# A change to a kernel

A Trainium2 kernel in Tile for eight cores. Each change is traced through the code before it is run; then its result is given, and at the end why.

## The inputs

From the reference program:

~~~python
D_MODEL = 1024
BATCH = 1
SEQ = 1024
DEPTH = 1
CHUNK = 64
Q_BLOCK = 128
HEAD_DIM_RWKV = 64
RWKV_DIM = D_MODEL // 2
RWKV_HEADS = RWKV_DIM // HEAD_DIM_RWKV
DECAY_LORA = 64
ICLR_LORA = 64
GATE_LORA = 160
GN_EPS = 64e-5
MLA_HEADS = D_MODEL // 128
Q_LORA = 384
KV_LORA = 256
QK_NOPE = 64
QK_ROPE = 32
V_HEAD = 64
QK_HEAD = QK_NOPE + QK_ROPE
ROPE_THETA = 10000.0
D_FF = 2752
LN_EPS = 1e-5
RMS_EPS = 1e-6
ALPHA = (2.0 * DEPTH) ** 0.25
BETA = (8.0 * DEPTH) ** -0.25
SHIFT_COLS = 3 * RWKV_DIM + DECAY_LORA + ICLR_LORA + GATE_LORA
MLA_COLS = Q_LORA + KV_LORA + QK_ROPE
IN_COLS = SHIFT_COLS + MLA_COLS + 2 * D_MODEL
kernel_name = "hybrid_rwkv7_mla_macaron_deepnorm"
_first_inputs = setup_float32
~~~

The reference program's inputs, by name, type and shape, before any split over the cores:

~~~text
x: bfloat16 [1, 1024, 1024]
ffn1_w1: bfloat16 [1, 1024, 2752]
ffn1_w3: bfloat16 [1, 1024, 2752]
ffn1_w2: bfloat16 [1, 2752, 1024]
ln1_g: bfloat16 [1, 1024]
ln1_b: bfloat16 [1, 1024]
w_in: bfloat16 [1, 1024, 4544]
mu_shift: bfloat16 [1, 1824]
w0: bfloat16 [1, 512]
w_decay_up: bfloat16 [1, 64, 512]
a0: bfloat16 [1, 512]
w_iclr_up: bfloat16 [1, 64, 512]
w_gate_up: bfloat16 [1, 160, 512]
k_k: bfloat16 [1, 512]
k_a: bfloat16 [1, 512]
r_k: bfloat16 [1, 8, 64]
gn_g: bfloat16 [1, 512]
gn_b: bfloat16 [1, 512]
q_norm_g: bfloat16 [1, 384]
w_q_up: bfloat16 [1, 384, 768]
kv_norm_g: bfloat16 [1, 256]
w_kv_up: bfloat16 [1, 256, 1024]
w_up_rwkv: bfloat16 [1, 512, 1024]
w_up_mla: bfloat16 [1, 512, 1024]
w_o: bfloat16 [1, 1024, 1024]
ln2_g: bfloat16 [1, 1024]
ln2_b: bfloat16 [1, 1024]
ffn2_w1: bfloat16 [1, 1024, 2752]
ffn2_w3: bfloat16 [1, 1024, 2752]
ffn2_w2: bfloat16 [1, 2752, 1024]
ln3_g: bfloat16 [1, 1024]
ln3_b: bfloat16 [1, 1024]
~~~

## The kernel

This version passes the check below. Parts that the changes do not touch are left out, as marked.

~~~python
import numpy as np
import ml_dtypes
import concourse.bass as bass
from concourse import mybir
from concourse.replica_groups import get_hbm_peer
from concourse.libnrt import PhysicalAddress, logical_to_physical_core_id, get_dma_mask_from_physical
BF = mybir.dt.bfloat16
F32 = mybir.dt.float32
AF = mybir.ActivationFunctionType
OP = mybir.AluOpType
AX = mybir.AxisListType
POOL = mybir.EngineType.Pool
# ... lines 13 to 30 left out
def _consts():
# ... lines 32 to 36 left out
    def put(name, a):
        a = np.asarray(a, np.float32)
        cols[name] = (sum(p.shape[1] for p in parts), a.shape[1])
        parts.append(a)
# ... lines 41 to 46 left out
    put("zero", np.zeros((n, n)))
# ... lines 48 to 72 left out
def kernel(tc, ins, outs):
    nc = tc.nc
    V, S, T, P = nc.vector, nc.scalar, nc.tensor, nc.gpsimd
# ... lines 76 to 84 left out
    with (
        tc.sbuf_pool(name="sb", bufs=1) as sb,
        tc.sbuf_pool(name="wp", bufs=WBUFS) as wp,
        tc.sbuf_pool(name="wk", bufs=2) as wk,
        tc.psum_pool(name="ps", bufs=4) as pp,
    ):
# ... lines 91 to 98 left out
        def dma(out, in_):
# ... lines 100 to 103 left out
            if gate[1]:
                if len(loads) >= gate[1]:
                    after(d, loads[-gate[1]], mybir.DependencyClass.Sync)
                loads.append(d)
# ... lines 108 to 113 left out
        def psum(dt=F32, n=512):
            return pp.tile([128, n], dt, name="psA", tag="a", bufs=3)
        def psm(dt=F32, n=512):
            return pp.tile([128, n], dt, name="psM", tag="m", bufs=2)
        def pst_(dt=F32, n=512):
            return pp.tile([128, n], dt, name="psT", tag="t", bufs=2)
        def psg(dt=F32, n=512):
            return pp.tile([128, n], dt, name="psG", tag="g", bufs=1)
        def flat(t):
            return t[:].rearrange("p j t -> p (j t)")
# ... lines 124 to 127 left out
        S.dma_start(out=ident_t[:], in_=id_d[:, :])
        nc.sync.dma_start(out=xp[:], in_=I["x"][bass.ds(128 - par_ * 128, 128), :])
        ident = ident_t[:]
# ... lines 131 to 133 left out
        for c in range(2):
# ... lines 135 to 137 left out
            f1.append((a, b, 256))
        for c0, c1 in ((512, 1024), (1024, FH)):
            f1.append((chunk(w1[:, :, c0:c1], 8, c1 - c0), chunk(w3[:, :, c0:c1], 8, c1 - c0), c1 - c0))
        cst = sb.tile([128, cst_np.shape[1]], BF, name="cst")
        nc.sync.dma_start(out=cst[:], in_=cst_d[:, :])
        def C(name):
            a, w = ccol[name]
            return cst[:, a:a + w]
# ... lines 146 to 148 left out
        P.dma_start(out=prow[0:14, :], in_=mu[0:1792].rearrange("(r f) -> r f", f=128))
        P.dma_start(out=prow[14:15, 0:32], in_=mu[1792:1824].rearrange("(r f) -> r f", r=1))
# ... lines 151 to 162 left out
        P.dma_start(out=ind4[:], in_=ind_d[:, :])
        P.dma_start(out=brow[:, 0, :], in_=I["w0"].rearrange("(r f) -> r f", r=4))
        P.dma_start(out=brow[:, 1, :], in_=I["a0"].rearrange("(r f) -> r f", r=4))
        ctab = sb.tile([128, 40], F32, name="ctab")
        P.dma_start(out=ctab[:], in_=core_d[bass.ds(pid_p, 1), :, :].rearrange("o p f -> (o p) f"))
        w2c = []
        for c in range(2):
            w2c.append(chunk(I["ffn1_w2"][c * 512:(c + 1) * 512, :].rearrange("(j p) d -> p j d", p=128), 4, D))
# ... lines 171 to 173 left out
        w2c.append(t[:].rearrange("p (k f) -> p k f", k=4))
# ... lines 175 to 182 left out
        wA = chunk(win[:, :, MLA0:MLA0 + 512], 8, 512)
        s2 = slot()
        wB = load(s2, 0, win[:, :, MLA0 + 512:MLA0 + 672], 8, 160)
        wqu = load(s2, 1280, I["w_q_up"].rearrange("(k p) f -> p k f", p=128), 3, 768)
        wrkv = {}
        wrkv["k"] = chunk(win[:, :, 512:1024], 8, 512)
        def rsqrt(out, in_, w, eps):
            t = wk.tile([128, 8], F32, name="rs_t")
            V.tensor_scalar(t[:, 0:w], in_, 1.0, eps, OP.mult, OP.add)
            P.tensor_tensor(out, t[:, 0:w], nh1[:].to_broadcast([128, w]), OP.pow)
        epsg = sb.tile([128, 1], F32, name="epsg")
# ... lines 194 to 199 stand in the diff
            st = wk.tile([128, 2, 6], F32, name="ln_st")
            for c in range(2):
                fill(c, slice(c * 512, (c + 1) * 512))
                V.bn_stats(st[:, c, :], u[:, c * 512:(c + 1) * 512])
            ag = wk.tile([128, 2], F32, name="ln_ag")
            V.bn_aggr(ag[:], st[:].rearrange("p a b -> p (a b)"))
            rs = wk.tile([128, 1], F32, name="ln_rs")
            rsqrt(rs[:], ag[:, 1:2], 1, eps)
            sls = [slice(c * 256, (c + 1) * 256) for c in range(4)]
            for c in (0, 3, 1, 2):
                V.scalar_tensor_tensor(u[:, sls[c]], u[:, sls[c]], ag[:, 0:1], lnp[n + "g"][:, sls[c]], OP.subtract, OP.mult)
            for c in (0, 3, 1, 2):
                if c == 3:
                    S.activation(u[:, sls[c]], u[:, sls[c]], AF.Identity, scale=rs[:])
                    P.tensor_tensor(out[:, sls[c]], u[:, sls[c]], lnp[n + "b"][:, sls[c]], OP.add)
                else:
                    V.scalar_tensor_tensor(out[:, sls[c]], u[:, sls[c]], rs[:], lnp[n + "b"][:, sls[c]], OP.mult, OP.add)
# ... lines 217 to 219 left out
        for i, src in enumerate((xo, xp)):
            pt = pst_(BF, 1024)
            for k in range(8):
                T.transpose(pt[:, k * 128:(k + 1) * 128], src[:, k * 128:(k + 1) * 128], ident)
            (V.tensor_copy if i == 0 else S.copy)(xT[:, :, i * 128:(i + 1) * 128], pt[:].rearrange("p (k t) -> p k t", k=8))
        hT = sb.tile([128, 11, 256], BF, name="ffn1_hT", tag="t7")
        j0 = 0
        for a, b, nco in f1:
            for c0 in range(0, nco, 256):
                nw = min(256, nco - c0)
                pa, pb = pst_(), psum()
# ... lines 231 to 237 left out
                si = wk.tile([128, 512], F32, name="ffn_si", tag="si", bufs=3)
                S.activation(si[0:m, 0:n * 256], pa[0:m, 0:n * 256], AF.Silu)
                V.tensor_tensor(hT[0:m, j0:j0 + n, :].rearrange("p j t -> p (j t)"), si[0:m, 0:n * 256],
                                pb[0:m, 0:n * 256], OP.mult)
                j0 += n
        def ffn1_out(t0, last=True):
            po = [psm(), psm()] if last else [psum(), psum()]
# ... lines 245 to 252 left out
        S.copy(pbf[:, 0:512], pq[0][:])
# ... lines 254 to 263 left out
        pst = psum(BF, 1024)
        T.transpose(pst[:, 0:64], prow[:], ident[0:64, 0:64])
# ... lines 266 to 270 left out
        V.tensor_scalar(omu[:], prm[:, 0:15], -1.0, 1.0, OP.mult, OP.add)
# ... lines 272 to 274 left out
        V.tensor_scalar(der[:, 4:8], prm[:, ka0:ka0 + 4], -0.5, 1.0, OP.mult, OP.add)
        rmask = sb.tile([128, 4, 128], BF, name="rmask", tag="tk")
        P.memset(rmask[:], 1.0)
        P.memset(rmask[:, :, 0:1], 0.0)
        for h in range(2):
            T.matmul(po[h][:], lhsT=ident, rhs=prx[:, h * 512:(h + 1) * 512], start=False, stop=True)
        u = sb.tile([128, D], F32, name="u")
        u_first = []
        def fill1(c, sl):
            u_first.append(V.scalar_tensor_tensor(u[:, sl], po[c][:], 0.5 / ALPHA, xo[:, sl], OP.mult, OP.add))
        h1 = sb.tile([128, D], F32, name="h1")
# ... lines 286 to 291 stand in the diff
        layer_norm(u, "ln1", 1e-5 / ALPHA ** 2, h1, fill1, tail)
        gate[0] = u_first[0]
        s1 = slot()
        wC = load(s1, 0, win[:, :, 1536:1824], 8, 288)
        wdec, wicl = s1[:, 2304:2816], s1[:, 2816:3328]
        dma(wdec[0:64, :], I["w_decay_up"])
        dma(wicl[64:128, :], I["w_iclr_up"])
        P.memset(wdec[64:128, :], 0.0)
        P.memset(wicl[0:64, :], 0.0)
        wrkv["v"] = chunk(win[:, :, 1024:1536], 8, 512)
        for c in (0, 3, 1, 2):
            sl = slice(c * 256, (c + 1) * 256)
            (P if c == 3 else V).tensor_tensor(h1l[:, sl], h1[:, sl], h1b[:, sl], OP.subtract)
        pth = [psm(BF, 512), psm(BF, 512)]
        ptl = pst_(BF, 1024)
# ... lines 307 to 319 stand in the diff
            cc.remote_dma_broadcast_einops(halos[:], halo[:], remote_sem=recv, repeat="R p f -> S p R f")
            cc.wait_inc(recv, 16, acquire=[halos[:]])
        hsel = sb.tile([128, 8, 8], F32, name="hsel")
        V.tensor_tensor(hsel[:], halos[:], ctab[:, 32:40].unsqueeze(2).to_broadcast([128, 8, 8]), OP.mult)
        hs1 = sb.tile([128, 8], F32, name="hs1")
        V.tensor_reduce(hs1[:], hsel[:].rearrange("p r k -> p k r"), AX.X, OP.add)
        have_halo = V.tensor_copy(hT1[:, :, 0], hs1[:])
        gate[:] = [have_halo, 1]
        wrkv["r"] = chunk(win[:, :, 0:512], 8, 512)
        s3 = slot()
        wkvu = load(s3, 0, I["w_kv_up"].rearrange("(k p) f -> p k f", p=128), 2, D)
# ... lines 331 to 340 left out
        def proj(w, c0, m, dst):
            for k in range(8):
                T.matmul(dst, lhsT=w[:, k, c0:c0 + m], rhs=hT1[:, k, :], start=(k == 0), stop=(k == 7))
        def shift_a(src, m, mrow):
            t = wk.tile([128, 128], F32, name="sh_t", bufs=2)
            S.activation(t[0:m, :], src[:, 1:129], AF.Identity, scale=omu[0:m, mrow:mrow + 1])
            return t
        def shift(dst, src, m, mrow):
            t = shift_a(src, m, mrow)
            V.scalar_tensor_tensor(dst, src[:, 0:128], prm[0:m, mrow:mrow + 1], t[0:m, :], OP.mult, OP.add)
        def ft(name, dt=F32):
            if name in ("gT", "bg", "RB", "eN"):
                return sb.tile([128, 4, 128], dt, name=name)
            if dt is BF:
                return sb.tile([128, 4, 128], dt, name="b_" + name, tag="b1", bufs=11)
            return sb.tile([128, 4, 128], dt, name="f_" + name, tag="f2", bufs=4)
        def bc(name):
            r, n = prm_rows[name]
            return prm[:, r:r + n].unsqueeze(2).to_broadcast([128, n, 128])
        def proj2(n, jj):
            pr = psm()
            for j in range(2):
                proj(wrkv[n], (2 * jj + j) * 128, 128, pr[:, j * 129:(j + 1) * 129])
            return pr
        def shift2(t, pr, jj, row):
            ts = [shift_a(pr[:, j * 129:(j + 1) * 129], 128, row + 2 * jj + j) for j in range(2)]
            for j in range(2):
                V.scalar_tensor_tensor(t[:, 2 * jj + j, :], pr[:, j * 129:j * 129 + 128],
                                       prm[:, row + 2 * jj + j:row + 2 * jj + j + 1], ts[j][:], OP.mult, OP.add)
# ... lines 370 to 374 left out
        def drain(g):
            for _ in g:
                pass
        idb = ident.unsqueeze(1).to_broadcast([128, 4, 128])
# ... lines 379 to 385 left out
        Cz = sb.tile([128, 4, 2, 128], BF, name="Cz")
# ... lines 387 to 389 left out
        for z in (Cz, Rz):
# ... lines 391 to 393 left out
        with tc.manual_schedule(engines={E.PE, E.DVE, E.Activation, E.Pool}):
            latf = sb.tile([128, 5, 128], BF, name="lath", tag="g0")
            latl = sb.tile([128, 5, 128], BF, name="latl", tag="g1")
            lsq = sb.tile([128, 5, 128], BF, name="lsq", tag="g2")
            plA, plB = pst_(), pst_()
            pl = [plA[:, j * 128:(j + 1) * 128] for j in range(4)] + [plB[:, 0:128]]
            def lat(s, src, js):
                for j in js:
                    w, c = (wA, j * 128) if j < 4 else (wB, 0)
                    for k in range(8):
                        T.matmul(pl[j], lhsT=w[:, k, c:c + 128], rhs=src[:, k, :], start=False, stop=False, skip_group_check=True)
                if 4 in js:
# ... lines 406 to 412 stand in the diff
            pw, pa_ = psum(), psum()
            for p, b in ((pw, 0), (pa_, 1)):
                T.matmul(p[:], lhsT=brow[:, b, :], rhs=ind4[:], start=True, stop=False)
            pc = psum()
            proj(wC, 0, 128, pc[:, 0:129])
            shift(lo[:, 0, :], pc[:, 0:129], 128, 12)
            S.activation(lob[0:64, 0, :], lo[0:64, 0, :], AF.Tanh)
            V.tensor_copy(lob[64:128, 0, :], lo[64:128, 0, :])
            kf = ft("p_k", BF)
            pk0 = proj2("k", 0)
# ... lines 423 to 426 left out
            lw, ta = ft("lw"), ft("ta", BF)
            shift2(kf, pk0, 0, 4)
            S.activation(flat(lw), pw[:], AF.Tanh, scale=0.5)
            pk1 = proj2("k", 1)
            S.activation(flat(ta), pa_[:], AF.Tanh, scale=0.5)
            S.preload_act_table_set("natural_log_exp_and_others")
            V.tensor_scalar(flat(lw), flat(lw), 1.0, None, OP.add)
            Lc = ft("Lc")
            V.tensor_tensor_scan(flat(Lc), flat(rmask), flat(lw), 0.0, OP.mult, OP.add)
            shift2(kf, pk1, 1, 4)
            kk, ksq = ft("kk"), ft("ksq", BF)
            V.tensor_tensor(kk[:], kf[:], bc("k_k"), OP.mult)
            S.activation(eL[:, :, 1:129], Lc[:], AF.Exp, scale=-0.5 * EM05)
            eN = ft("eN")
            S.activation(eN[:], Lc[:], AF.Exp, scale=0.5 * EM05)
# ... lines 442 to 461 stand in the diff
            bh = ft("bh", BF)
            V.scalar_tensor_tensor(flat(bh), flat(kk), 0.5, flat(rn), OP.mult, OP.mult)
            fk, kh = ft("fk", BF), ft("kh", BF)
            V.scalar_tensor_tensor(flat(fk), flat(ta), -1.0, flat(kfh), OP.add, OP.mult)
            P.tensor_tensor(flat(fk), flat(fk), flat(kf), OP.add)
            P.tensor_tensor(flat(kh), flat(fk), flat(eN), OP.mult)
            ng0 = prm_rows["q_norm_g"][0]
            rms = sb.tile([128, 2], F32, name="rms")
            rst = sb.tile([128, 2], F32, name="rst")
            qpe = sb.tile([128, 9, 32], F32, name="qpe", tag="g3")
            def latf_out(j):
                S.activation(latf[:, j, :], pl[j], AF.Identity, scale=prm[:, ng0 + j:ng0 + j + 1])
            for j in range(4):
                latf_out(j)
            AA = sb.tile([128, 2, 8, 128], BF, name="AA", tag="u")
            ATc, ALc = AA[:, 0], AA[:, 1]
# ... lines 478 to 480 left out
            def heads(p, lh, z, g, swap=False):
                for i in range(4):
                    h = 4 * g + i
                    a, b = lh[:, h // 2, :], z[:, h // 2, h % 2, :]
                    T.matmul(p[:, i * 128:(i + 1) * 128], lhsT=b if swap else a, rhs=a if swap else b, start=True, stop=True)
            def masked(dst, p, mask, g):
                V.tensor_tensor(dst[:, 4 * g:4 * g + 4, :], p[:].rearrange("p (h t) -> p h t", h=4),
                                C(mask).unsqueeze(1).to_broadcast([128, 4, 128]), OP.mult)
            def masked_slow(dst, p, mask, g):
                dv = dst[:, 4 * g:4 * g + 4, :]
                S.copy(dv, p[:].rearrange("p (h t) -> p h t", h=4))
                P.tensor_tensor(dv, dv, C(mask).unsqueeze(1).to_broadcast([128, 4, 128]), OP.mult)
            def unmasked(dst, p, g):
                S.copy(dst[:, 4 * g:4 * g + 4, :], p[:].rearrange("p (h t) -> p h t", h=4))
            lv = {}
            def level(l, g, eng, src):
                t = sb.tile([128, 4, 128], BF, name="lv%d_%d" % (l, g))
                eng.tensor_tensor(t[:], src, C("lv%d" % l).unsqueeze(1).to_broadcast([128, 4, 128]), OP.mult)
                lv[l, g] = t
            Dm, Dt, pt_ = [None, None], [None, None], []
            for g in range(2):
# ... lines 502 to 518 stand in the diff
            elb = eL[:, :, 128:129].to_broadcast([128, 4, 128])
            rf = ft("p_r", BF)
            for g in range(2):
# ... lines 522 to 527 stand in the diff
                p = psg(BF, 1024) if g == 0 else psum(BF, 1024)
# ... lines 529 to 535 stand in the diff
            ut = [wk.tile([128, 2, 256], BF, name="Y%d" % g, bufs=1) for g in range(2)]
            def product(g, l, mat, rhs, mask, odd, dst):
                p = psum()
                for i in range(4):
                    T.matmul(p[:, i * 64:(i + 1) * 64], lhsT=mat[:, 4 * g + i, :], rhs=half(rhs[g][:, i, :], l, odd),
                             start=True, stop=True)
                mk = half(C(mask), l, odd).unsqueeze(1).to_broadcast([128, 4, 64 >> l, 1 << l])
                V.tensor_tensor(dst[g][:, l % 2, :].rearrange("p (h n b) -> p h n b", h=4, b=1 << l),
                                p[:, 0:256].rearrange("p (h n b) -> p h n b", h=4, b=1 << l), mk, OP.mult)
            def grow(g, l, mat, d, z, odd):
                p = psum()
                T.matmul(p[:, 0:256], lhsT=ident, rhs=half(flat(d[g]), l, odd), start=True, stop=False)
# ... lines 548 to 550 left out
                S.copy(half(flat(d[g]), l, odd), p[:, 0:256].rearrange("p (n b) -> p n b", b=1 << l))
            def inverse():
                for l in range(1, 6):
                    if l < 5:
                        for g in range(2):
                            product(g, l, ATc, Dm, "lv%d" % l, 0, zt)
                    if l == 1:
                        unmasked(ALc, pals[0], 0)
                        p = psum()
                        heads(p, bh, Cz, 1, True)
                        unmasked(ALc, p, 1)
# ... lines 562 to 567 left out
                    yield
                    for g in range(2):
                        grow(g, l, Dm, Dt, ut, 1)
                    yield
            X = sb.tile([128, 8, 128], BF, name="X", tag="r2")
            tok = {}
            def token_major(n, src):
                ptt = psm(BF, 1024)
                for j in range(4):
                    T.transpose(ptt[:, j * 128:(j + 1) * 128], src[:, j, :], ident)
                t = sb.tile([128, 512], BF, name="tok_" + n, tag="tk" if n == "k" else "tok_" + n)
# ... lines 579 to 587 stand in the diff
                P.tensor_tensor(bT[:], bh[:], elb, OP.mult)
                yield
                pk_ = []
                for g in range(2):
                    p = psm()
                    heads(p, kh, Cz, g)
                    pk_.append(p)
                    yield
                    masked_slow(AKc, p, "masksu", g)
                    if g == 0:
                        P.tensor_tensor(kT[:], kh[:], elb, OP.mult)
                out = token_major("v", vf)
# ... lines 600 to 605 left out
                for g in range(2):
                    p = psm()
                    for i in range(4):
                        h = 4 * g + i
                        j, par = h // 2, h % 2
                        T.matmul(p[:, i * 128:i * 128 + 64], lhsT=Cz[:, j, par, :], rhs=ident[:, par * 64:par * 64 + 64],
# ... lines 612 to 615 left out
                    S.activation(X[:, 4 * g:4 * g + 4].rearrange("p h f -> p (h f)"), p[:], AF.Copy, scale=-1.0)
                out = token_major("k", kT)
                for g in range(2):
                    level(6, g, P, ATc[:, 4 * g:4 * g + 4, :])
                yield
                out()
                for jj in range(2):
                    pr = proj2("r", jj)
                    yield
                    shift2(rf, pr, jj, 0)
                for par in range(2):
                    ps_ = slice(par * 64, par * 64 + 64)
# ... lines 628 to 635 stand in the diff
                            T.matmul(p[:, j * 128:(j + 1) * 128], lhsT=wG[q][:, k, j * 128:(j + 1) * 128], rhs=hi[:, k, :],
                                     start=(k == 0), stop=(k == 7))
                        yield
                    S.activation(tg[:, 4 * q:4 * q + 4, :].rearrange("p j t -> p (j t)"), p[:], AF.Tanh, scale=0.5)
                    yield
            RB, bg, gT = ft("RB", BF), ft("bg", BF), ft("gT", BF)
            def gate_side():
                pc2 = psg()
                proj(wC, 128, 128, pc2[:, 0:129])
                proj(wC, 256, 32, pc2[0:32, 129:258])
                yield
                t1_, t2_ = shift_a(pc2[:, 0:129], 128, 13), shift_a(pc2[0:32, 129:258], 32, 14)
                V.scalar_tensor_tensor(lo[:, 1, :], pc2[:, 0:128], prm[:, 13:14], t1_[:], OP.mult, OP.add)
                V.scalar_tensor_tensor(lo[0:32, 2, :], pc2[0:32, 129:257], prm[0:32, 14:15], t2_[0:32, :], OP.mult, OP.add)
                yield
                S.activation(sg[:, 0, :], lo[:, 1, :], AF.Tanh, scale=0.5)
                S.activation(sg[0:32, 1, :], lo[0:32, 2, :], AF.Tanh, scale=0.5)
                P.tensor_scalar(lob[:, 1, :], sg[:, 0, :], 0.5, 0.5, OP.mult, OP.add)
                P.tensor_scalar(lob[0:32, 2, :], sg[0:32, 1, :], 0.5, 0.5, OP.mult, OP.add)
# ... lines 655 to 662 left out
                S.copy(flat(gT), pg[:])
                yield
            def bonus():
                rk, rk2 = ft("rk", BF), ft("rk2", BF)
                P.tensor_tensor(flat(rk), flat(rf), flat(fk), OP.mult)
                P.tensor_tensor(rk2[:], rk[:], bc("r_k"), OP.mult)
                yield
                yield
                pb_ = psg()
                T.matmul(pb_[:], lhsT=C("bones"), rhs=flat(rk2), start=True, stop=True)
                yield
                V.tensor_tensor(flat(bg), pb_[:], flat(vf), OP.mult)
                P.tensor_tensor(bg[:], bg[:], bc("gn_b"), OP.add)
                P.tensor_tensor(flat(bg), flat(bg), flat(gT), OP.mult)
# ... lines 677 to 685 stand in the diff
                latf_out(4)
                S.copy(qpe[:, 8, :], plB[:, 128:160])
                for j in range(5):
                    S.activation(lsq[:, j, :], pl[j], AF.Square)
                for j in range(2):
                    latl_out(j)
                yield
                pk = psg()
                for j in range(3):
                    T.matmul(pk[:, 64:65], lhsT=lsq[:, j, :], rhs=C("ones")[:, 0:1], start=(j == 0), stop=(j == 2))
                for j in range(2):
# ... lines 697 to 705 stand in the diff
                def q_out(hs, pqv):
                    S.activation(snd[:, hs, 0:64], pqv[:, :, 0:64], AF.Identity, scale=rst[:, 0:1])
                    S.activation(qpe[:, hs, :], pqv[:, :, 64:96], AF.Identity, scale=rst[:, 0:1])
                    yield
                    V.scalar_tensor_tensor(snd[:, hs, 96:160], pqv[:, :, 0:64], rst[:, 0:1], snd[:, hs, 0:64], OP.mult, OP.subtract)
                def kv_out(hs, pkvv):
                    S.activation(snd[:, hs, 192:256], pkvv[:, :, 0:64], AF.Identity, scale=rst[:, 1:2])
                    S.activation(snd[:, hs, 384:448], pkvv[:, :, 64:128], AF.Identity, scale=rst[:, 1:2])
                    yield
                    V.scalar_tensor_tensor(snd[:, hs, 288:352], pkvv[:, :, 0:64], rst[:, 1:2], snd[:, hs, 192:256], OP.mult,
                                           OP.subtract)
# ... lines 717 to 721 left out
                for n, g in (("q", 0), ("q", 1), ("k", 0), ("k", 1)):
# ... lines 723 to 725 left out
                    p = pst_()
# ... lines 727 to 732 left out
                    todo.append((q_out if n == "q" else kv_out)(hs, p[:, 0:w].rearrange("p (h f) -> p h f", h=4)))
                    flush()
                    if (n, g) == ("k", 0):
                        cosb = ctab[:, 0:16].unsqueeze(1).to_broadcast([128, 9, 16])
                        sinb = ctab[:, 16:32].unsqueeze(1).to_broadcast([128, 9, 16])
# ... lines 738 to 746 left out
                V.tensor_tensor(rp[:, :, 16:32], rt[:, 2], rt[:, 3], OP.add)
                kp = rp[:, 8:9, :].to_broadcast([128, 8, 32])
                yield
                S.copy(snd[:, :, 64:96], rp[:, 0:8, :])
                S.copy(snd[:, :, 256:288], kp)
                yield
                V.tensor_tensor(snd[:, :, 160:192], rp[:, 0:8, :], snd[:, :, 64:96], OP.subtract)
                V.tensor_tensor(snd[:, :, 352:384], kp, snd[:, :, 256:288], OP.subtract)
                with tc.collective(replica_groups=G8, shared_outs=[rcv[:]], sems=1, stream="qkv") as cc:
                    (recv,) = cc.sems
                    cc.remote_dma_broadcast_einops(rcv[:], snd[:], remote_sem=recv, rearrange="R p S f -> S p R f")
                    cc.wait_inc(recv, 16, acquire=[rcv[:]])
                yield
            g_rhs, g_mla = rhs(), mla()
            g_gate = gates()
# ... lines 762 to 768 stand in the diff
                for g in range(2):
                    p = psm()
                    heads(p, bh, Rz, g)
                    masked(ATr, p, "maskiu", g)
                    yield
                for g in range(2):
                    p = psm()
                    heads(p, kh, Rz, g)
                    masked_slow(AKr, p, "maskiu", g)
                    yield
            W = sb.tile([128, 8, 128], BF, name="W", tag="W")
            def solve():
                xs, ys = [None, None], [None, None]
                for g in range(2):
                    px = psm()
                    xs[g] = wk.tile([128, 4, 128], BF, name="Z%d" % g, bufs=1)
                    for i in range(4):
                        T.matmul(px[:, i * 128:(i + 1) * 128], lhsT=Dt[g][:, i, :], rhs=X[:, 4 * g + i, :], start=True, stop=True)
                    (S.copy if g == 0 else V.tensor_copy)(flat(xs[g]), px[:])
                yield
                for g in range(2):
                    py = psm()
                    for i in range(4):
                        T.matmul(py[:, i * 128:(i + 1) * 128], lhsT=lv[6, g][:, i, :], rhs=xs[g][:, i, :], start=True, stop=True)
                    ys[g] = wk.tile([128, 4, 128], BF, name="Y%d" % g, bufs=1)
                    (S.copy if g == 0 else V.tensor_copy)(flat(ys[g]), py[:])
                yield
                for g in range(2):
                    pw2 = psm()
                    T.matmul(pw2[:], lhsT=ident, rhs=flat(xs[g]), start=True, stop=False)
                    for i in range(4):
                        T.matmul(pw2[:, i * 128:(i + 1) * 128], lhsT=Dt[g][:, i, :], rhs=ys[g][:, i, :], start=False, stop=(i == 3))
                    (S.copy if g == 0 else V.tensor_copy)(W[:, 4 * g:4 * g + 4].rearrange("p h f -> p (h f)"), pw2[:])
                yield
            tg = sb.tile([128, 16, 128], BF, name="tg")
            qk = {}
            def qk_t():
                for n, o, tg_ in (("qh", 0, "q0"), ("kh", 192, "q1"), ("ql", 96, "q2"), ("kl", 288, "q3")):
                    t = sb.tile([96, 8, 128], BF, name="T_" + n, tag=tg_)
                    p = pst_(BF, 1024)
                    for i in range(8):
                        T.transpose(p[0:96, i * 128:(i + 1) * 128], rcv[:, i, o:o + 96], ident)
                    (S.copy if n[0] == "q" else V.tensor_copy)(flat(t), p[0:96, :])
                    qk[n] = flat(t)
                    yield
            drain(g_mla)
            g_qk = qk_t()
            merge(solve(), (g_qk, 1), (g_gate, 1))
            pm, pm2 = psm(), psm()
            for h in range(8):
# ... lines 819 to 823 left out
                T.matmul(o, lhsT=ident[:, par * 64:par * 64 + 64], rhs=dP[:, j, par * 64:par * 64 + 64],
# ... lines 825 to 829 left out
            for par in range(2):
                ps_ = slice(par * 64, par * 64 + 64)
                V.tensor_copy(msgv[ps_, :, par, par * 64:par * 64 + 64], pmv[ps_])
                S.copy(msgv[ps_, :, par, 128:192], pmv2[ps_])
# ... lines 834 to 838 left out
            drain(g_qk)
# ... lines 840 to 842 left out
            def attend(i):
                nk = 128 * (i + 1)
                qs = slice(i * 128, i * 128 + 128)
                mx = wk.tile([128, 8], F32, name="mx", bufs=4)
                pss = []
                for b, c0 in enumerate(range(0, nk, 512)):
                    c1 = min(nk, c0 + 512)
                    ps_s = psum()
                    w = c1 - c0
                    T.matmul(ps_s[:, 0:w], lhsT=qk["qh"][:, qs], rhs=qk["kh"][:, c0:c1], start=True, stop=False)
                    if c1 == nk:
                        T.matmul(ps_s[:, w - 64:w], lhsT=C("amaskl")[0:96, :], rhs=C("amaskr")[0:96, :], start=False,
                                 stop=False, skip_group_check=True)
                    T.matmul(ps_s[:, 0:w], lhsT=qk["ql"][:, qs], rhs=qk["kh"][:, c0:c1], start=False, stop=False)
                    T.matmul(ps_s[:, 0:w], lhsT=qk["qh"][:, qs], rhs=qk["kl"][:, c0:c1], start=False, stop=True)
                    V.reduce_max(mx[:, b:b + 1], ps_s[:, 0:w], AX.X)
                    pss.append((ps_s, c0, w))
# ... lines 860 to 863 left out
                pr_ = wk.tile([128, 1024], BF, name="prob", tag="si", bufs=3)
                for b, (ps_s, c0, w) in enumerate(pss):
                    S.activation(pr_[:, c0:c0 + w], ps_s[:, 0:w], AF.Exp, bias=mx[:, 2:3], scale=SCALE,
                                 accum_out=mx[:, 3 + b:4 + b])
                yield
                if len(pss) == 2:
                    V.tensor_tensor(mx[:, 3:4], mx[:, 3:4], mx[:, 4:5], OP.add)
                V.reciprocal(mx[:, 5:6], mx[:, 3:4])
                ptp = pst_(BF, 1024)
                for c in range(i + 1):
                    T.transpose(ptp[:, c * 128:(c + 1) * 128], pr_[:, c * 128:(c + 1) * 128], ident)
                pT = wk.tile([128, 8, 128], BF, name="probT")
                (V.tensor_copy if i % 2 else S.copy)(pT[:, 0:i + 1, :].rearrange("p a b -> p (a b)"), ptp[:, 0:nk])
                yield
                po_ = pst_()
# ... lines 879 to 881 left out
            def attention(blocks):
                live = []
                for i in list(blocks) + [None, None]:
                    if i is not None:
                        live.append(attend(i))
# ... lines 887 to 890 left out
            def scan():
                for c in range(7):
                    pS = psm()
                    T.matmul(pS[:, 0:64], lhsT=ident, rhs=mrc[:, c, 128:192], start=True, stop=False)
# ... lines 895 to 897 left out
            def output_side():
# ... lines 899 to 904 left out
                for par in range(2):
                    ps_ = slice(par * 64, par * 64 + 64)
                    V.tensor_tensor(RB[ps_], pRv[ps_], Rz[ps_, :, par, :], OP.add)
                yield
            src_ = sb.tile([128, 8, 64], BF, name="Src", tag="g3")
            def tail_streams():
                yield from receptance()
                yield from output_side()
                yield from scan()
# ... lines 914 to 919 left out
                T.matmul(pY[:], lhsT=C("zero"), rhs=cst[:, 0:512], start=True, stop=False)
# ... lines 921 to 927 left out
                yield
                for h in range(8):
                    T.matmul(py(h), lhsT=src_[:, h, :], rhs=RB[:, h // 2, :], start=False, stop=False, skip_group_check=True)
                T.matmul(pY[:], lhsT=C("zero"), rhs=cst[:, 0:512], start=False, stop=True)
                S.copy(flat(yb), pY[:])
                yield
                pyc = psm()
                T.matmul(pyc[:], lhsT=C("cen"), rhs=flat(yb), start=True, stop=True)
                S.activation(flat(ysq), pyc[:], AF.Square)
                yield
# ... lines 938 to 946 stand in the diff
            orc = sb.tile([128, 8, 64], BF, name="orc", tag="g1")
            with tc.collective(replica_groups=G8, shared_outs=[orc[:]], sems=1, stream="att") as cc:
# ... lines 949 to 964 stand in the diff
                for i in range(4):
                    d = (4 * g + i) * 128
                    for k in range(4):
                        T.matmul(p[:, i * 128:(i + 1) * 128], lhsT=w[:, k, d:d + 128], rhs=src[:, k, :],
                                 start=(k == 0), stop=(k == 3))
            for g in range(2):
                p = psum()
# ... lines 972 to 983 stand in the diff
                sl = slice(g * 512, (g + 1) * 512)
                t = wk.tile([128, 512], F32, name="mixt", tag="si", bufs=3)
                V.scalar_tensor_tensor(t[:], tg[:, 8 + 4 * g:12 + 4 * g, :].rearrange("p j t -> p (j t)"), 1.0, p[:], OP.add,
                                       OP.mult)
                V.tensor_tensor(flat(mxb)[:, sl], t[:], flat(mix)[:, sl], OP.add)
            po = [pst_(), pst_()]
            for k0 in (0, 4):
                for h, k in [(h, k) for h in range(2) for k in range(k0, k0 + 4)]:
                    T.matmul(po[h][:], lhsT=mxb[:, k, :], rhs=wo[k // 4][:, k % 4, h * 512:(h + 1) * 512],
                             start=(k == 0), stop=(k == 7))
        u2 = sb.tile([128, D], F32, name="u")
        def fill2(c, sl):
            V.scalar_tensor_tensor(u2[:, sl], po[c][:], 0.5 / ALPHA, h1[:, sl], OP.mult, OP.add)
        h2 = sb.tile([128, D], F32, name="h1")
        h2b = sb.tile([128, D], BF, name="h1b")
        def tail2(c, sl):
            S.copy(h2b[:, sl], h2[:, sl])
        layer_norm(u2, "ln2", 1e-5 / ALPHA ** 2, h2, fill2, tail2)
        hT2 = sb.tile([128, 8, 128], BF, name="hT2", tag="m0")
        pth = [psum(BF, 512), psum(BF, 512)]
        for c in (0, 1, 6, 7, 2, 3, 4, 5):
            o = (c % 4) * 128
            T.transpose(pth[c // 4][:, o:o + 128], h2b[:, c * 128:(c + 1) * 128], ident)
        V.tensor_copy(hT2[:, 0:4, :].rearrange("p k t -> p (k t)"), pth[0][:])
        S.copy(hT2[:, 4:8, :].rearrange("p k t -> p (k t)"), pth[1][:])
# ... lines 1009 to 1012 left out
        for c in range(6):
# ... lines 1014 to 1017 left out
            f2.append((chunk(w1[:, :, c0:c0 + nco], 8, nco), chunk(w3[:, :, c0:c0 + nco], 8, nco), nco))
        w2c = []
        for c in range(5):
            w2c.append(chunk(I["ffn2_w2"][c * 512:(c + 1) * 512, :].rearrange("(j p) d -> p j d", p=128), 4, D))
# ... lines 1022 to 1024 left out
        w2c.append(t[:].rearrange("p (k f) -> p k f", k=4))
        load_ln("ln3")
        hT = sb.tile([128, 22, 128], BF, name="ffn2_hT", tag="t7")
        for c in range(6):
            a, b, nco = f2[c]
            pa, pb = pst_(), psum()
# ... lines 1031 to 1036 left out
            si = wk.tile([128, 512], F32, name="ffn_si", tag="si", bufs=3)
            for m, j0, j1 in ([(128, 0, 4)] if nco == 512 else [(128, 0, 1), (64, 1, 2)]):
                sl = slice(j0 * 128, j1 * 128)
                S.activation(si[0:m, sl], pa[0:m, sl], AF.Silu)
                V.tensor_tensor(hT[0:m, c * 4 + j0:c * 4 + j1, :].rearrange("p j t -> p (j t)"),
                                si[0:m, sl], pb[0:m, sl], OP.mult)
# ... lines 1043 to 1050 left out
        def fill3(c, sl):
            V.scalar_tensor_tensor(u3[:, sl], po[c][:], 0.5 / ALPHA, h2[:, sl], OP.mult, OP.add)
        ot = sb.tile([128, D], BF, name="h1b")
        layer_norm(u3, "ln3", 1e-5 / ALPHA ** 2, ot, fill3)
        ev = [sb.tile([128, D], BF, name="ev%d" % r, tag=t_) for r, t_ in enumerate(("q0", "q1", "q2", "q3", "r2", "W", "m1", "tg"))]
# ... lines 1056 to 1075 left out
~~~

## The check

Each version is built for the chip and then run in the instruction-level simulator with its race detector on. The run must end, and the outputs must be finite and agree with the reference within bounds. A version can fail by a data race, a semaphore race, a deadlock, NaN or inf, wrong values, a read of memory that it has not written, or a refusal by the build. The simulator fills memory that was never written with NaN and refuses most reads of bytes that still belong to an earlier tile. Tile gives a tile its slot at its first write; tiles of one tag take their slots in the order in which the code first writes them, while other ready work may be reordered; a deadlock over slots is found when the kernel is built. The race detector takes semaphore waits and drains, with what follows from them, as order. Queue order serves between TensorE's matmuls and transposes, except in the row-tile case below; on another engine it does not order a compute instruction's write after an earlier compute instruction's read, whatever the distance. It also counts as data races, when nothing orders them, two engines on one PSUM bank and 32-partition quadrant, reads included; two matmuls from different row tiles of one tiling mode into one bank and quadrant; and two Pool instructions in which different Q7 cores both read or both write the same 16 partitions, the cores being counted from each operand's start partition. A wait on an engine's compute instruction covers its earlier compute instructions. Most reads of SBUF or PSUM bytes last written under another tensor's name are refused, padding included.

## Change 1, to the kernel above

~~~diff
--- before.py
+++ after.py
@@ -194,6 +194,8 @@
         P.memset(epsg[:], 64e-5)
         c8l2 = sb.tile([128, 1], F32, name="c8l2")
         P.memset(c8l2[:], 8.0 * float(np.log(2.0)))
+        eps6 = sb.tile([128, 1], F32, name="eps6")
+        P.memset(eps6[:], 1e-6)
         nh1 = sb.tile([128, 1], F32, name="nh1")
         P.memset(nh1[:], -0.5)
         def layer_norm(u, n, eps, out, fill, tail=None):
@@ -286,6 +288,7 @@
         h1b = sb.tile([128, D], BF, name="h1b")
         h1l = sb.tile([128, D], BF, name="h1l", tag="m0")
         hT1 = sb.tile([128, 8, 129], BF, name="hT1")
+        hi = sb.tile([128, 8, 128], BF, name="hi")
         lT1 = sb.tile([128, 8, 128], BF, name="lT1", tag="m1")
         def tail(c, sl):
             S.copy(h1b[:, sl], h1[:, sl])
@@ -307,13 +310,14 @@
         for c in (0, 1, 6, 7, 2, 3, 4, 5):
             o = (c % 4) * 128
             T.transpose(pth[c // 4][:, o:o + 128], h1b[:, c * 128:(c + 1) * 128], ident)
-        V.tensor_copy(hT1[:, 0:4, 1:129], pth[0][:].rearrange("p (k t) -> p k t", k=4))
-        S.copy(hT1[:, 4:8, 1:129], pth[1][:].rearrange("p (k t) -> p k t", k=4))
+        V.tensor_copy(hi[:, 0:4, :], pth[0][:].rearrange("p (k t) -> p k t", k=4))
+        S.copy(hi[:, 4:8, :], pth[1][:].rearrange("p (k t) -> p k t", k=4))
         for c in range(8):
             T.transpose(ptl[:, c * 128:(c + 1) * 128], h1l[:, c * 128:(c + 1) * 128], ident)
         lT1_i = S.copy(flat(lT1), ptl[:])
         halo = sb.tile([128, 8], BF, name="halo")
-        V.tensor_copy(halo[:], hT1[:, :, 128])
+        V.tensor_copy(halo[:], hi[:, :, 127])
+        V.tensor_copy(hT1[:, :, 1:129], hi[:])
         halos = sb.tile([128, 8, 8], BF, name="halos")
         with tc.collective(replica_groups=G8, shared_outs=[halos[:]], sems=1, stream="halo") as cc:
             (recv,) = cc.sems
@@ -406,7 +410,6 @@
                     for k in range(8):
                         T.matmul(plB[:, 128:160], lhsT=src[:, k, :], rhs=wB[:, k, 128:160], start=False, stop=False,
                                  skip_group_check=True)
-            hi = hT1[:, :, 1:129]
             T.matmul(plA[:], lhsT=C("zero"), rhs=cst[:, 0:512], start=True, stop=False)
             T.matmul(plB[:], lhsT=C("zero"), rhs=cst[:, 0:512], start=True, stop=False)
             lat(0, hi, (0, 1, 2, 3, 4))
@@ -442,20 +445,31 @@
             S.activation(flat(ksq), flat(kk), AF.Square)
             kfh = ft("kfh", BF)
             P.tensor_tensor(kfh[:], kf[:], der[:, 0:4].unsqueeze(2).to_broadcast([128, 4, 128]), OP.mult)
-            lat(1, lT1[:], (0, 1))
+            vf = ft("p_v", BF)
+            raw = wk.tile([128, 4, 129], BF, name="sh_0", tag="si", bufs=3)
+            t1 = wk.tile([128, 4, 128], F32, name="sh_1", tag="si", bufs=3)
+            t2 = wk.tile([128, 4, 128], F32, name="sh_2", tag="si", bufs=3)
+            raw_out = []
+            def vproj(jj):
+                pr = proj2("v", jj)
+                raw_out.append((raw[:, 2 * jj:2 * jj + 2, :], pr[:, 0:258].rearrange("p (j t) -> p j t", j=2)))
+            vproj(0)
+            lat(1, lT1[:], (0,))
             pn = psum()
             T.matmul(pn[:], lhsT=C("bones"), rhs=flat(ksq), start=True, stop=True)
-            lat(1, lT1[:], (2, 3))
+            lat(1, lT1[:], (1, 2, 3))
             T.matmul(plA[:], lhsT=C("zero"), rhs=cst[:, 0:512], start=False, stop=True)
+            vproj(1)
             rn = ft("rn")
             ke, ab = ft("ke"), ft("ab")
             V.tensor_tensor(ke[:], kk[:], eL[:, :, 0:128], OP.mult)
             V.tensor_scalar(flat(rn), pn[:], 1e-24, None, OP.max)
             V.scalar_tensor_tensor(flat(ab), flat(ta), 1.0, flat(eN), OP.add, OP.mult)
             V.tensor_tensor(flat(kk), flat(kk), flat(ab), OP.mult)
+            S.copy(*raw_out[0])
             S.activation(flat(rn), flat(rn), AF.Ln, scale=65536.0)
             S.activation(flat(rn), flat(rn), AF.Exp, scale=-0.5, bias=c8l2[:])
-            S.preload_act_table_set("exp_and_others")
+            S.copy(*raw_out[1])
             for par, eng in ((1, P), (0, V)):
                 ps_ = slice(par * 64, par * 64 + 64)
                 eng.tensor_tensor(Cz[ps_, :, par, :], ke[ps_], rn[ps_], OP.mult)
@@ -502,17 +516,6 @@
                 p = psum()
                 heads(p, bh, Cz, g)
                 pt_.append(p)
-            lat(1, lT1[:], (4,))
-            T.matmul(plB[:], lhsT=C("zero"), rhs=cst[:, 0:512], start=False, stop=True)
-            pal = psum()
-            heads(pal, bh, Cz, 0, True)
-            vf = ft("p_v", BF)
-            raw = wk.tile([128, 4, 129], BF, name="sh_0", tag="si", bufs=3)
-            t1 = wk.tile([128, 4, 128], F32, name="sh_1", tag="si", bufs=3)
-            t2 = wk.tile([128, 4, 128], F32, name="sh_2", tag="si", bufs=3)
-            def vproj(jj):
-                pr = proj2("v", jj)
-                S.copy(raw[:, 2 * jj:2 * jj + 2, :], pr[:, 0:258].rearrange("p (j t) -> p j t", j=2))
             def latl_out(j):
                 V.scalar_tensor_tensor(latl[:, j, :], pl[j], prm[:, ng0 + j:ng0 + j + 1], latf[:, j, :], OP.mult, OP.subtract)
             bT, kT, dP = ft("bT", BF), ft("kT", BF), ft("dP", BF)
@@ -522,6 +525,12 @@
                 level(0, g, V, pt_[g][:].rearrange("p (h t) -> p h t", h=4))
                 Dt[g] = wk.tile([128, 4, 128], BF, name="Dt%d" % g, bufs=1)
                 V.tensor_tensor(Dt[g][:], lv[0, g][:], idb, OP.add)
+            for g in range(2):
+                V.tensor_copy(ATc[:, 4 * g:4 * g + 4, :], pt_[g][:].rearrange("p (h t) -> p h t", h=4))
+            lat(1, lT1[:], (4,))
+            T.matmul(plB[:], lhsT=C("zero"), rhs=cst[:, 0:512], start=False, stop=True)
+            pal = psum()
+            heads(pal, bh, Cz, 0, True)
             pals = [pal]
             for g in range(2):
                 Dm[g] = wk.tile([128, 4, 128], BF, name="Dm%d" % g, bufs=1)
@@ -529,7 +538,6 @@
                 for i in range(4):
                     T.transpose(p[:, i * 128:(i + 1) * 128], Dt[g][:, i, :], ident)
                 S.copy(flat(Dm[g]), p[:, 0:512])
-                unmasked(ATc, pt_[g], g)
             def half(ap, l, odd):
                 return ap.rearrange("p (n two b) -> p n two b", two=2, b=1 << l)[:, :, odd, :]
             zt = [wk.tile([128, 2, 256], BF, name="Z%d" % g, bufs=1) for g in range(2)]
@@ -579,9 +587,6 @@
                 tok[n] = t
                 return lambda: S.copy(t[:], ptt[:, 0:512])
             def rhs():
-                vproj(0)
-                yield
-                vproj(1)
                 P.tensor_tensor(t1[:], raw[:, :, 1:129], omu[:, 8:12].unsqueeze(2).to_broadcast([128, 4, 128]), OP.mult)
                 P.tensor_tensor(t2[:], raw[:, :, 0:128], prm[:, 8:12].unsqueeze(2).to_broadcast([128, 4, 128]), OP.mult)
                 P.tensor_tensor(flat(vf), flat(t1), flat(t2), OP.add)
@@ -628,8 +633,8 @@
                     P.tensor_tensor(Rz[ps_, :, par, :], rf[ps_], eL[ps_, :, 1:129], OP.mult)
                 yield
             tg = sb.tile([128, 16, 128], BF, name="tg")
-            def gate_tiles():
-                for q in range(4):
+            def gate_tiles(qs):
+                for q in qs:
                     p = psg()
                     for j in range(4):
                         for k in range(8):
@@ -677,9 +682,10 @@
                 P.tensor_tensor(gT[:], gT[:], bc("gn_g"), OP.mult)
                 yield
             def gates():
+                yield from gate_tiles((0, 1))
                 yield from gate_side()
                 yield from bonus()
-                yield from gate_tiles()
+                yield from gate_tiles((2, 3))
             snd = sb.tile([128, 8, 448], BF, name="snd", tag="t7")
             rcv = sb.tile([128, 8, 448], BF, name="rcv")
             def mla():
@@ -697,9 +703,9 @@
                     T.matmul(pk[:, 65:66], lhsT=lsq[:, 3 + j, :], rhs=C("ones")[:, 0:1], start=(j == 0), stop=(j == 1))
                 latl_out(2)
                 yield
-                V.tensor_scalar(rms[:, 0:1], pk[:, 64:65], 1.0 / 384, 1e-6, OP.mult, OP.add)
-                V.tensor_scalar(rms[:, 1:2], pk[:, 65:66], 1.0 / 256, 1e-6, OP.mult, OP.add)
-                P.tensor_tensor(rst[:], rms[:], nh1[:].to_broadcast([128, 2]), OP.pow)
+                S.activation(rms[:, 0:1], pk[:, 64:65], AF.Ln, scale=1.0 / 384, bias=eps6[:])
+                S.activation(rms[:, 1:2], pk[:, 65:66], AF.Ln, scale=1.0 / 256, bias=eps6[:])
+                S.activation(rst[:], rms[:], AF.Exp, scale=-0.5)
                 latl_out(3)
                 latl_out(4)
                 todo = []
@@ -762,7 +768,7 @@
             for n, _ in enumerate(inverse()):
                 next(g_mla, 0)
                 next(g_rhs, 0)
-                if n >= 13:
+                if n >= 5:
                     next(g_gate, 0)
             drain(g_rhs)
             def receptance():
@@ -938,9 +944,16 @@
                 pvr = psm()
                 T.matmul(pvr[:], lhsT=C("bones"), rhs=flat(ysq), start=True, stop=True)
                 V.tensor_tensor(flat(yc), pyc[:], flat(gT), OP.mult)
-                out_["pvr"] = pvr
-                yield
-            out_ = {}
+                yield
+                drain(g_gate)
+                S.preload_act_table_set("natural_log_exp_and_others")
+                yr = ft("yr")
+                S.activation(flat(yr), pvr[:], AF.Ln, scale=1.0 / 64, bias=epsg[:])
+                S.activation(flat(yr), flat(yr), AF.Exp, scale=-0.5)
+                V.tensor_tensor(flat(yc), flat(yc), flat(yr), OP.mult)
+                V.tensor_tensor(flat(yz), flat(yc), flat(bg), OP.add)
+                yield
+            yz = ft("yz", BF)
             yb, ysq, yc = ft("yb", BF), ft("ysq", BF), ft("yc")
             g_tail = tail_streams()
             merge(attention(range(7, -1, -1)), (g_tail, 1), (g_gate, 1))
@@ -949,16 +962,7 @@
                 (recv,) = cc.sems
                 cc.remote_dma_broadcast_einops(orc[:], osd[:], remote_sem=recv, rearrange="R p S f -> S p R f")
                 cc.wait_inc(recv, 16, acquire=[orc[:]])
-            drain(g_gate)
-            S.preload_act_table_set("natural_log_exp_and_others")
             drain(g_tail)
-            pvr = out_["pvr"]
-            yr = ft("yr")
-            S.activation(flat(yr), pvr[:], AF.Ln, scale=1.0 / 64, bias=epsg[:])
-            S.activation(flat(yr), flat(yr), AF.Exp, scale=-0.5)
-            V.tensor_tensor(flat(yc), flat(yc), flat(yr), OP.mult)
-            yz = ft("yz", BF)
-            V.tensor_tensor(flat(yz), flat(yc), flat(bg), OP.add)
             mix = sb.tile([128, 8, 128], BF, name="mix", tag="r2")
             mxb = sb.tile([128, 8, 128], BF, name="mxb", tag="m1")
             def up(w, src, g, p):
@@ -972,12 +976,14 @@
                 up(wur, yz, g, p)
                 V.scalar_tensor_tensor(flat(mix)[:, g * 512:(g + 1) * 512],
                                        tg[:, 4 * g:4 * g + 4, :].rearrange("p j t -> p (j t)"), 1.0, p[:], OP.add, OP.mult)
-            oT = ft("oT", BF)
-            p = pst_(BF, 1024)
-            orf = orc[:].rearrange("p h f -> p (h f)")
-            for j in range(4):
-                T.transpose(p[:, j * 128:(j + 1) * 128], orf[:, j * 128:(j + 1) * 128], ident)
-            S.copy(flat(oT), p[:, 0:512])
+                if g == 1:
+                    continue
+                oT = ft("oT", BF)
+                p = pst_(BF, 1024)
+                orf = orc[:].rearrange("p h f -> p (h f)")
+                for j in range(4):
+                    T.transpose(p[:, j * 128:(j + 1) * 128], orf[:, j * 128:(j + 1) * 128], ident)
+                S.copy(flat(oT), p[:, 0:512])
             for g in range(2):
                 p = psum()
                 up(wum, oT, g, p)
~~~

### Trace

1. The hunks, in order.
 - `eps6` [128,1] F32, Pool memset to 1e-6.
 - `hi` becomes its own SBUF tile [128,8,128] BF.
 - The transposed h1b lands in `hi`; `halo` reads `hi[:, :, 127]`; a Vector copy fills `hT1[:, :, 1:129]`.
 - The alias `hi = hT1[:, :, 1:129]` goes.
 - `vf` (tag b1), `raw`, `t1`, `t2` (tag si, bufs 3) and the v projections move ahead of the rn chain; `lat(1, ...)` is split differently; `S.preload_act_table_set("exp_and_others")` goes.
 - `lat(1, (4,))`, the plB close and `pal` move after the Dt loop; `ATc` is copied by Vector there instead of by `unmasked`.
 - `rhs()` loses vproj; `gate_tiles(qs)` is split in two; rms goes through Ln/Exp; the gate starts at n >= 5.
 - The yr/yz tail moves into the generator; `oT` is computed inside the g == 0 pass.

2. `hi`. Writers: `V.tensor_copy(hi[:, 0:4, :], ...)` and `S.copy(hi[:, 4:8, :], ...)`, together k = 0..7, t = 0..127. Readers: halo at 127, which is old hT1 column 128; the hT1 copy to columns 1..128; `lat(0, hi, ...)` with `src[:, k, :]` [128,128]; the gate tiles with `hi[:, k, :]`. Column 0 of hT1 is still written by `have_halo`. `proj` reads all 129 columns after both writes. Tile draws the edges from Vector and Scalar. The tile is 2048 bytes per partition, small growth; the total cannot be formed from the printed lines.

3. `eps6`: Pool writes SBUF, Scalar reads it as bias [128,1], the same form as `c8l2`. Ln(x/384 + 1e-6), then Exp(-0.5·) equals (mean+eps)^-0.5. `rms` is written in columns 0 and 1 and read whole. Input `pk` is PSUM, which Scalar may read. Column 65's accumulation group opens with start=True after column 64's group is finished, as before.

4. PSUM rotation around the v projections. Tag m has 2 slots and `psm()` serves `proj2`. Earlier m tiles: pk0, pk1, read by shift2. `vproj(0)` takes the slot of pk0 and `vproj(1)` that of pk1; `shift2(kf, pk0, ...)` and `shift2(kf, pk1, ...)` are both written earlier. The readers `S.copy(*raw_out[0])` and `S.copy(*raw_out[1])` follow both vprojs, and no third psm tile is asked between. Does manual schedule on PE, DVE, Activation and Pool make a cycle? PE: vproj(0) waits for pk0's shift (DVE and Activation, earlier). PE then lat, pn, lat, vproj(1), waiting for pk1's shift. Activation: `S.copy(raw_out[0])` waits for vproj(0) only; the Ln waits for DVE's rn max, which waits for pn. No loop.

5. Tag a has 3 slots: pw, pa_, pc, pn, then the two pt_ tiles, then pal, then the Dm transposes. Dm's loop uses `psg` for g = 0 and `psum` for g = 1. Order of a: pn(4th), pt_[0], pt_[1], pal(slot of pn), psum for g = 1 (slot of pt_[0]). pal needs pn released: `V.tensor_scalar(flat(rn), pn[:], ...)`, earlier. The g = 1 transpose tile needs pt_[0] released: its readers are `level(0, ...)` and the new `V.tensor_copy(ATc[...])`, both written before. Previously `unmasked(ATc, pt_[0], 0)` was on Activation before g = 1's transposes. Lines 480 to 500 left out might add others, but the shown order closes.

6. pt_ values: ATc becomes a raw copy, PSUM F32 to SBUF BF, the same content as the Activation copy. ATc has tag-u storage AA; its consumers are inverse products and `level(6, ...)`, all later.

7. plB. The lat group for j = 4 (lo) accumulates with start=False between the zero matmuls; the closing zero has stop=True and now comes after Dt. Readers of plB: `latf_out(4)`, `latl_out(4)` and `S.copy(qpe[:, 8, :], plB[:, 128:160])` sit in mla, and lsq too. All follow. For plA: `lat(1, (0,))`, `lat(1, (1,2,3))`, then the stop; each j is covered once. `latf_out(0..3)` reads after. Both tiles hold tag t until mla's last read: `latl_out(4)` comes before `p = pst_()`.

8. Tag si: 3 slots, F32 [128,512] being 2048 bytes. Earlier takers are ffn_si. raw (1032 bytes), t1, t2 take one each, and each is first written in code order raw, t1, t2. raw is now written before rn's tail, t1/t2 by Pool in `rhs()`. Next taker is `prob` in attend, after. `vf` is taken in tag b1 at its first write in `rhs()`, not at the call, so moving the `ft` call changes nothing in the slot order.

9. Tag b1 (11 bufs) and tag f2 (4 bufs) must be checked for the new order. yr and yc use f2. `yr` is first written inside the generator, after `yc`, as before. `yz` (b1) first write comes after yb, ysq; `ft("yz")` is called earlier, the write later. Now `oT` follows yz as before. With gates reordered, rk and rk2 (b1) in `bonus()` come before tiles 2,3; in-b1 takers relative to bT, kT, dP, rf may shift, since g_gate now begins at n >= 5 instead of 13.

10. Gate at n >= 5. `inverse()` yields twice per level, and the third yield on lines 562 to 567 is possible; the old threshold 13 shows at least 14 yields. How far does g_gate get by the end? Before the change: gate_side first, then bonus, which reads `rf` and `vf`. `g_gate` also runs in `merge(solve(), ...)` and later. In `gate_tiles` the `yield` sits in the j loop, so each q takes 4 yields plus one after its `S.activation(tg[:, 4 * q:4 * q + 4, :]...)`: 5 steps per q, 10 for q = 0, 1. Printed yields of `inverse()` give at least 10 trips (n = 0..9), so at least 5 steps fall in n = 5..9; the fifth writes q = 0. With 15 trips, n = 5..14 gives 10 steps and both q = 0 and q = 1 are written in this loop. `bonus()` still runs after `drain(g_rhs)`, so `rf` and `vf` are written in time.

11. Which `tg` do those writes reach? The name is bound twice in `kernel`: `tg = sb.tile([128, 16, 128], BF, name="tg")` just above `def gate_tiles`, and the same line again after `solve()`, just before `qk = {}`. `gate_tiles` reads `tg` as a closure variable, so it uses whichever tile is bound when the step runs. Before the change the loop had at most the trips n >= 13, spent in `gate_side` (three or more yields), and gate tiles came last, after the second binding: all four q went to the second tile. Now q = 0, and with 15 trips q = 1, are traced before the second line and go to the first tile; q = 2, 3 go to the second.

12. The reader is `tg[:, 4 * g:4 * g + 4, :]` in the `up(wur, yz, g, p)` loop, traced with the second tile. For g = 0 it reads rows 0..3, which under the second tile no printed line writes. Both tiles have the default tag from name "tg" in `sb` with bufs = 1, so the second takes the same bytes at its first write (q = 1 or q = 2), and rows 0..3 still hold the first tile's bytes. The numbers there would be right, yet they were last written under the other tile, and the check refuses such a read. Nothing relabels them.

13. Remaining places. `drain(g_gate)` inside `output` code run from `g_tail`: `merge` also steps g_gate, but from outside that generator, so no re-entry shows. `yz` is complete after `drain(g_tail)`. For oT inside g == 0, `psum`, then `pst_` for the transposes; `oT` is [128,4,128] and is used after the loop. The tail's removed `pvr` hand-over leaves pvr read within its own step.

14. Forecast. The certain fault is the read in step 12: it is fixed by Python binding at trace time, on every schedule, and precedes any output. No race or deadlock found competes with it. The version should fail by reading, through the second `tg`, bytes that still belong to the first.

Verdict before the run: it reads memory that it has not written, or goes out of bounds (chance of passing: 5 in 100).

### Result

The version read memory that it had not written, or went out of bounds.

~~~text
concourse.bass_interp.WorkerFailure: Worker process crashed during simulation: 1 (exit code 1), 2 (exit code 1), 3 (exit code 1), 4 (exit code 1), 5 (exit code 1), 6 (exit code 1), 7 (exit code 1), 8 (exit code 1)
Worker 1 raised RuntimeError: Attempt to read data for sbuf tensor tg_1543 (id: 148) accessed memory that's potentially conflicting with
- tg_1040 (line 635, id: 130)
(The other workers' errors are in this exception's `raised`, and on stderr.)
~~~

## Why change 1 failed

Another version passed the same check. Against the failing version:

~~~diff
--- before.py
+++ after.py
@@ -806,7 +806,6 @@
                         T.matmul(pw2[:, i * 128:(i + 1) * 128], lhsT=Dt[g][:, i, :], rhs=ys[g][:, i, :], start=False, stop=(i == 3))
                     (S.copy if g == 0 else V.tensor_copy)(W[:, 4 * g:4 * g + 4].rearrange("p h f -> p (h f)"), pw2[:])
                 yield
-            tg = sb.tile([128, 16, 128], BF, name="tg")
             qk = {}
             def qk_t():
                 for n, o, tg_ in (("qh", 0, "q0"), ("kh", 192, "q1"), ("ql", 96, "q2"), ("kl", 288, "q3")):
~~~

The kernel binds `tg` twice with the same line, `tg = sb.tile([128, 16, 128], BF, name="tg")`: once above `gate_tiles`, once before `qk = {}`. `gate_tiles` looks the name up when each step runs. With `yield from gate_tiles((0, 1))` placed first in `gates()` and the gate started at `n >= 5`, the write `S.activation(tg[:, 4 * q:4 * q + 4, :]...)` for at least q = 0 is traced while the first tile is bound. The later writes, and the read `tg[:, 4 * g:4 * g + 4, :]` after `up(wur, yz, g, p)`, use the second. Both share one slot (`bufs=1`, default tag), so the read of rows 0 to 3 meets bytes last written under the first name. The message names exactly two tiles, `tg_1543` read against `tg_1040`; that the read is the g = 0 one is likely. The deciding rule comes from the check: most reads of bytes last written under another tensor's name are refused.

The single repair hunk deletes the second binding, so all four q write the tile that is read; this cures the mismatch. On a chip the harm is unclear: the bytes might survive in the shared slot, but no run on a chip is shown.

The trace in hindsight. The forecast was right, by the real cause. Steps 10 to 12 decided it: the early gate steps, the name bound twice, and the read through the second tile. Step 5's slot count holds for the printed lines: on three slots come pw, pa_, pc, then pn, pt_[0], pt_[1], then pal in pn's slot and the g = 1 tile in pt_[0]'s. Its remark that lines 480 to 500 are left out is false: the gap there is lines 478 to 480, and lines 481 to 500 are printed. Step 8 holds only for the first half of `raw`: `S.copy(*raw_out[1])` comes after the Ln and Exp of `rn`. Step 13 is false where it says that `pvr` is read within its own step: a `yield` and `drain(g_gate)` stand between the matmul that writes it and the Ln that reads it, though both are now in one generator. None of these touches the verdict. Steps 5, 9 and 10 leaned on left-out lines; step 9 left the b1 order open, and the passing version, which keeps every other hunk, settles it for the simulator.

To carry over. When a change makes a generator run earlier, check each closure name it uses for a second binding between its old and new place, and which tile each write and read then reaches.
